# A change to a kernel

A Trainium2 kernel in raw Bass. Each change is traced through the code before it is run; then its result is given, and at the end why.

## The inputs

From the reference program:

~~~python
D_MODEL = 1024
BATCH = 1
SEQ = 256
DEPTH = 1
DEC_BATCH = 8
DEC_SEQ = 8
PAST_LEN = 2048
PAGE_SIZE = 128
MIX_WIDTH = D_MODEL
RET_WIDTH = MIX_WIDTH // 2
RET_HEADS = 4
RET_HEAD_DIM = RET_WIDTH // RET_HEADS
MLSTM_WIDTH = MIX_WIDTH - RET_WIDTH
MLSTM_HEADS = 4
MLSTM_HEAD_DIM = MLSTM_WIDTH // MLSTM_HEADS
CONV_WIDTH = 4
CHUNK = 128
ROPE_BASE = 10000.0
N_EXPERTS = 32
TOP_K = 4
D_FF = D_MODEL
SWIGLU_LIMIT = 7.0
SWIGLU_ALPHA = 1.702
EXPERT_BLOCK = 128
N_MOD = 6
EPS = 1e-6
PROJ_SIZES = (RET_WIDTH, RET_WIDTH, RET_WIDTH, RET_WIDTH, 2 * MLSTM_WIDTH, MLSTM_WIDTH, MLSTM_WIDTH, MLSTM_HEADS, MLSTM_HEADS)
PROJ_COLS = sum(PROJ_SIZES)
kernel_name = 'hybrid_retention_mlstm_moe_step'
_drawn_inputs = setup_inputs
def setup_inputs(seed: int = 0) -> dict:
    key = jax.random.key(seed)
    ks = iter(jax.random.split(key, 32))
    f32 = jnp.float32
    def nrm(shape, scale):
        return jax.random.normal(next(ks), shape, f32) * scale
    return {
        'x_prompt': nrm((BATCH, SEQ, D_MODEL), 1.0),
        'x_sample': nrm((DEC_BATCH, DEC_SEQ, D_MODEL), 1.0),
        'c_prompt': nrm((BATCH, D_MODEL), 1.0),
        'c_sample': nrm((DEC_BATCH, D_MODEL), 1.0),
        'state_ret': nrm((DEPTH, DEC_BATCH, RET_HEADS, RET_HEAD_DIM, RET_HEAD_DIM), 0.5),
        'state_mlstm_c': nrm((DEPTH, DEC_BATCH, MLSTM_HEADS, MLSTM_HEAD_DIM, MLSTM_HEAD_DIM), 0.5),
        'state_mlstm_n': nrm((DEPTH, DEC_BATCH, MLSTM_HEADS, MLSTM_HEAD_DIM), 0.5),
        'state_mlstm_m': nrm((DEPTH, DEC_BATCH, MLSTM_HEADS), 1.0),
        'state_conv': nrm((DEPTH, DEC_BATCH, CONV_WIDTH - 1, 2 * MLSTM_WIDTH), 1.0),
        'w_mod': nrm((DEPTH, D_MODEL, N_MOD * D_MODEL), 0.5 * D_MODEL ** -0.5),
        'b_mod': nrm((DEPTH, N_MOD * D_MODEL), 0.02),
        'g_mix': 1.0 + nrm((DEPTH, D_MODEL), 0.02),
        'g_ffn': 1.0 + nrm((DEPTH, D_MODEL), 0.02),
        'w_in': nrm((DEPTH, D_MODEL, PROJ_COLS), D_MODEL ** -0.5),
        'b_igate': nrm((DEPTH, MLSTM_HEADS), 0.1),
        'b_fgate': jnp.linspace(3.0, 6.0, MLSTM_HEADS, dtype=f32)[None, :] + nrm((DEPTH, MLSTM_HEADS), 0.1),
        'w_conv': nrm((DEPTH, CONV_WIDTH, 2 * MLSTM_WIDTH), CONV_WIDTH ** -0.5),
        'b_conv': nrm((DEPTH, 2 * MLSTM_WIDTH), 0.02),
        'g_ret': 1.0 + nrm((DEPTH, RET_HEADS, RET_HEAD_DIM), 0.02),
        'g_mlstm': 1.0 + nrm((DEPTH, MLSTM_HEADS, MLSTM_HEAD_DIM), 0.02),
        'w_out': nrm((DEPTH, MIX_WIDTH, D_MODEL), MIX_WIDTH ** -0.5),
        'w_router': nrm((DEPTH, D_MODEL, N_EXPERTS), D_MODEL ** -0.5),
        'b_router': nrm((DEPTH, N_EXPERTS), 0.01),
        'w_up': nrm((DEPTH, N_EXPERTS, D_MODEL, 2 * D_FF), D_MODEL ** -0.5),
        'b_up': nrm((DEPTH, N_EXPERTS, 2 * D_FF), 0.02),
        'w_down': nrm((DEPTH, N_EXPERTS, D_FF, D_MODEL), D_FF ** -0.5),
        'b_down': nrm((DEPTH, N_EXPERTS, D_MODEL), 0.02),
        'g_final': 1.0 + nrm((D_MODEL,), 0.02),
    }
def setup_inputs(seed=0):
    import zlib
    import numpy as np
    out = dict(_drawn_inputs(seed))
    spreads = {}
    factors = {'g_ffn': 3.414,
     'g_ret': 7.69,
     'g_mlstm': 8.0,
     'b_router': 5.831,
     'b_up': 8.0,
     'b_down': 33.583,
     'g_final': 9.349}
    for name, (base, spread) in spreads.items():
        noise = np.random.default_rng([zlib.crc32(name.encode()), seed]).standard_normal(out[name].shape)
        drawn = base * np.exp(spread * noise) if base else spread * noise
        out[name] = __import__('jax').numpy.asarray(drawn.astype(out[name].dtype))
    for name, factor in factors.items():
        out[name] = (out[name] * factor).astype(out[name].dtype)
    return out
~~~

## The kernel

This version passes the check below. Parts that the changes do not touch are left out, as marked.

~~~python
import numpy as np
import concourse.bass as bass
from concourse import mybir
from contextlib import ExitStack
D = 1024
KD = D // 128
SEQ, NSEQ, TS = 256, 8, 8
NTOK = SEQ + NSEQ * TS
NT = 3
ROWS = [128, 128, 64]
H = 4
HD = 128
# ... lines 13 to 54 left out
    t["slots"] = np.tile(np.arange(1, ROUNDS * 128 + 1, dtype=f), (128, 1))
# ... lines 56 to 64 left out
def build(nc, a):
# ... lines 66 to 71 left out
    with ctx:
        WORDS = 53200
        mem = ctx.enter_context(nc.sbuf_tensor("mem", [128, WORDS], F32))
# ... lines 75 to 127 left out
        nT = at(take(64), 2, 32)
        wg_off = take(KD * 8)
        wg = at(wg_off, KD, 8)
        ones_bf = at_bf(wg_off, 128)
        wr = at(take(KD * NE), KD, NE)
        selS_off = take(4 * 64)
        selS = at(selS_off, 4, 64); bsel_down = at_bf(selS_off, 128)
        pos = at(take(NT * 33), NT, 33)
        gate = at(take(NT * 33), NT, 33)
        route = at_bf(take(NT * NE // 2), NT, NE)
        brout = at(take(NE), NE)
        counts = at(take(35), 35)
        counts_i = mem[:, cursor[0]:cursor[0] + 35].bitcast(I32)
        take(35)
        hr = at(take(4), 4)
        mv2 = at(take(8), H, 2)
        top8 = at(take(24), NT, 8)
        idx8 = mem[:, cursor[0]:cursor[0] + 24].bitcast(U32).rearrange("p (t k) -> p t k", t=NT)
        take(24)
        idxf = at(take(24), NT, 8)
        nmax = at(take(4), 4)
        logit = at(take(96), NT, 32)
        pexp = at(take(96), NT, 32)
        ss = at(take(12), 12)
        halves = at(take(4), 4)
        rs = at(take(8), 8)
        B0 = cursor[0]
        o = B0
        hT = at(o, KD, NTOK)
        comb = at(o + 1280, 2, H, HD + 1)
        xg = at(o, KD, 128)
        Pg = at(o + 1024, NT, 128); G = at(o + 1408, NTOK)
        o += KD * NTOK
        modr = at(o, 12, 128)
        yd = at(o, 2, 512)
        gateA_p = at(o, D); gateA_s = at(o + D, 512)
        o += 1536
        modT = at(o, 48, 9); o += 432
        rk = at(o, NT, 512); rv = at(o + 1536, NT, 512); yfin = at(o, NT, D); prow = at(o + 1536, D)
        acc = yfin; o += 3072
        mo = at(o, NT, 512); rg = at(o + 1536, NT, 512); xin = at(o, NT, D)
        h2p = at_bf(o, 3, NT, D); o += 3072
        rq = at(o, NT, 512); crow = at(o, D)
        brow_late = at(o + 1024, 512); modr_late = at(o, 4, 128); nrm = at(o + 512, H, 128); o += 1536
        gateF_p = at(o, D); gateF_s = at(o + D, D)
        xpp = at(o, KD, 3 + SEQ); xps = at(o + KD * (3 + SEQ), KD, NSEQ, 3 + TS)
        o += KD * (3 + SEQ) + KD * NSEQ * (3 + TS)
        o5 = o
        qkT = at(o, KD, NTOK); o += KD * NTOK
        rT = at(o, KD, NTOK); xnT = rT; o += KD * NTOK
        x2 = at(o5, NT, D)
        lgT = at(o5 + 6144, NTOK)
        bias = at(o5 + 3072, 768)
        bias_parts = at_bf(o5 + 3840, 3, 768)
        gt_ = at(o5 + 3072, 2, 512); sg = at(o5 + 4096, 2, 512); li = at(o5 + 5120, 2, 512)
        actT = at(o5 + 6144, KD, 128); bparts = at_bf(o5 + 7168, 3 * D)
        gfin = li; yd_gated = sg; yd_last_gated = gt_
        yd_last = at(2 * SLOT, 2, 512); G_last = at(2 * SLOT + D, NTOK)
        assert o5 + 7168 + 1536 <= WORDS, o5 + 8704
        vaug = at(o, NT, H, HD + 1); o += NT * H * (HD + 1)
        Wm = at(o, NT, H, 128); o += 1536
        tmpA = at(o, H, 128); o += 512
        assert o <= WORDS, o
        o = 4 * SLOT
        S0_near = at(o, 2, NSEQ, HD + 1); brow = at(o, 512)
        o += 2 * NSEQ * (HD + 1)
        QM = at(o, 2, NSEQ, 72); QMF = at(o, 2, 576); o += 1152
        vmask0 = at(o, 2, 4, HD); convrow = at(o, D); lgTm = at(o, NTOK); o += 1024
        Cst = at(o, 2, H, HD + 1); gst = at(o, 4, 128); o += 2 * H * (HD + 1)
        sT = at(o, H, 128); cbuf = at(o, KD, 27); o += 512
        tmpB = at(o, H, 128); o += 512
        km = at(o, NT, 512); o += 1536
        gtok = at(o, NT, 8); o += 24
        nrow = at(o, 128); o += 128
        mlS = at(o, H, NSEQ); o += 32
        assert o <= 6 * SLOT, o
        def vmask(i):
            return vmask0[:, i % 2]
        def S0(i):
            return S0_near[:, i] if i < 2 else at(2 * SLOT + (i - 2) * NSEQ * (HD + 1), NSEQ, HD + 1)
# ... lines 208 to 213 stand in the diff
        def tmpA_v(n):
            return tmpA.rearrange("p h j -> p (h j)")[0:n, 0:H * n]
        sems = {}
        def S(name):
            if name not in sems:
                sems[name] = ctx.enter_context(nc.semaphore(name))
            return sems[name]
        loaded = [S(f"slot{c}_loaded") for c in range(4)]
        used = [S(f"slot{c}_used") for c in range(4)]
        UP, DOWN = 4, 4
        PIECES = UP + DOWN
        piece_in = [S(f"piece{c}_in") for c in range(PIECES)]
        piece_done = [S(f"piece{c}_done") for c in range(PIECES)]
        def up_slot(c, *shape):
            return at(c * SLOT, *shape)
        def down_slot(c, *shape):
            return at(4 * SLOT + c * SLOT // 2, *shape)
        def last_slot(c, *shape):
            return at(c * SLOT // 2, *shape)
        def dealt(k):
            return slice(256 * (k // 2) + k % 2, 256 * (k // 2) + 256, 2)
        def by_size(eng, count, f):
            if count is None:
                f(SIZES[3])
                return
            with eng.If(count <= SIZES[1]):
                with eng.If(count <= SIZES[0]):
                    f(SIZES[0])
                with eng.Else():
                    f(SIZES[1])
                eng.nop()
            with eng.Else():
                with eng.If(count <= SIZES[2]):
                    f(SIZES[2])
                with eng.Else():
                    f(SIZES[3])
                eng.nop()
        def flat(bank0, n):
            return psum[:, bank0:bank0 + -(-n // 512), :].rearrange("p b n -> p (b n)")[:, 0:n]
        def rows_of(t):
            return flat(2 if t < 2 else 6, D)
        def chained(eng, name):
            n = [0]
            def step(ins):
                n[0] += 1
                ins.then_inc(S(name), 1)
                eng.wait_ge(S(name), n[0])
            return step
        COL = {"rq": 0, "rk": 512, "rv": 1024, "rg": 1536, "mqk0": 2048, "mqk1": 2560, "mv": 3072, "mo": 3584}
        CH = (["mod0", "mod1", "mod2", "mod3", "mqk0", "mod4", "mqk1", "mod5", "rq", "mod10", "rk", "mod11",
               "mv", "rv", "rg", "mo", "mod6", "mod7", "mod8", "mod9", "out0", "out1"])
        NCH = len(CH)
        USES = [len(range(c, NCH, 4)) for c in range(4)]
        def chunk_source(name):
            if name.startswith("mod"):
                return a["mod_chunks"][int(name[3:])]
            if name.startswith("out"):
                return a["out_chunks"][int(name[3:])]
            return a["in_chunks"][COL[name] // 512]
        BANKS = 6
        OUTS = ["c", "mod0"] + [f"xnT{k}" for k in range(4)] + ["mod1"] + [f"xnT{k}" for k in range(4, KD)]
        OUTS += ["par", "nstate", "mod2", "modT0", "modT1", "mod3", "modT2", "modT3"]
        for n in range(4, 16):
            c = CH[n]
            if c.startswith("mod"):
                OUTS.append(c)
            elif c.startswith("mqk"):
                OUTS += [f"{c}_{m}" for m in range(4)]
                if c == "mqk1":
                    OUTS += ["gates", "gatesT"]
            else:
                OUTS += [f"{c}_{t}" for t in range(NT)]
                if c == "mv":
                    OUTS += [f"km{t}" for t in range(NT)] + ["conv0", "conv1"]
                if c == "rv":
                    OUTS += [f"rT{h}" for h in range(2 * H)]
                if c == "rg":
                    OUTS += ["gateA_s"]
        Q = {n: q for q, n in enumerate(OUTS)}
        NQ = len(OUTS)
# ... lines 294 to 301 left out
        def _(sp):
# ... lines 303 to 388 left out
            with sp.If(most > BIG_BLOCK):
# ... lines 390 to 396 left out
            with sp.Else():
# ... lines 398 to 405 left out
        def _(pe):
# ... lines 407 to 512 left out
            for n in range(4, 16):
# ... lines 514 to 520 left out
                if name.startswith("mqk"):
                    for m in range(4):
# ... lines 523 to 529 left out
                        if m == 3:
                            last.then_inc(used[n % 4], 1)
                            pe.wait_ge(used[n % 4], n // 4 + 1)
                            pe.nop().then_inc(S("projected"), 1)
                        else:
                            last.then_inc(S("projected"), 1)
                else:
                    for t in range(NT):
# ... lines 538 to 552 left out
                        if t == 2:
                            last.then_inc(used[n % 4], 1)
                            pe.wait_ge(used[n % 4], n // 4 + 1)
                            pe.nop().then_inc(S("projected"), 1)
# ... lines 557 to 792 left out
            pe.nop().then_inc(used[0], 1)
            out_product(2, 1)
            pe.wait_ge(S("outproj"), 6)
            pe.nop().then_inc(used[1], 1)
# ... lines 797 to 819 left out
            def gather(i, count, turned):
# ... lines 821 to 829 left out
                if turned is not None:
                    pe.wait_ge(S("actT_ready"), turned)
                if count is None:
                    products(128)
                    return
                with pe.If(count <= 64):
                    products(64)
                with pe.Else():
                    products(128)
            def up_products(slots, weights):
                if slots in (32, 96):
                    w = weights.rearrange("p (l n) -> p l n", l=2)
                    return [(psum[32 * q:32 * q + 32, g, :], slice(32 * g, 32 * g + 32), w[:, :, 256 * q:256 * q + 256])
                            for g in range(slots // 32) for q in range(4)]
                if slots == 64:
                    return [(psum[64 * q:64 * q + 64, lin, :], slice(0, 64),
                             weights[:, D * lin + 512 * q:D * lin + 512 * q + 512])
                            for lin in range(2) for q in range(2)]
                return [(psum[:, b, :], slice(0, 128), weights[:, 512 * b:512 * b + 512]) for b in range(4)]
            def up(ig, it, slots):
                pe.wait_ge(S("xg_ready"), ig + 1)
                for c in range(UP):
                    pe.wait_ge(piece_in[c], 16 * (it + 1))
                    for h in range(2):
                        for out, cols, moving in up_products(slots, up_slot(c, 2, 2 * D)[:, h, :]):
                            last = pe.matmul(out, xg[:, 2 * c + h, cols], moving, start=(c + h == 0), stop=False)
                    last.then_inc(piece_done[c], 1)
                pe.wait_ge(S("bsel_ready"), it + 1)
                for out, cols, moving in up_products(slots, bparts[:, 0:2 * D]):
                    last = pe.matmul(out, bsel[:, cols], moving, start=False, stop=True)
                last.then_inc(S("up_done"), 1)
            def turn_activations(it, slots):
                pe.wait_ge(S("act_ready"), it + 1)
                for j in range(KD * slots // 128):
                    last = pe.transpose(flat(4, D)[:, 128 * j:128 * j + 128],
                                        gt_.rearrange("p u (w i h) -> p u w h i", w=2, h=2)[:, j // 4, j // 2 % 2, j % 2, :],
                                        ident)
                last.then_inc(S("act_turned"), 1)
            def down(it, slots, end):
                home, place = (0, last_slot) if end else (UP, down_slot)
                tiles = 1 if slots == 96 else 128 // slots
                pieces = KD // tiles
                pe.wait_ge(S("actT_ready"), it + 2)
                pe.wait_ge(S("bsel_down_ready"), it + 1)
                for u in range(2):
                    pe.matmul(psum[0:slots, 6 + u, :], bsel_down[:, 0:slots],
                              bparts[:, 2 * D + 512 * u:2 * D + 512 * u + 512], start=True, stop=False)
                last = [None] * DOWN
                for j in range(pieces):
                    for u in range(2):
                        for q in range(tiles):
                            piece = q * pieces + j
                            c = piece // 2
                            if slots == 96:
                                turned = actT.rearrange("p j s -> p (j s)")[:, 0:8 * slots] \
                                    .rearrange("p (j s) -> p j s", j=KD)[:, piece, :]
                            else:
                                turned = actT[:, j, slots * q:slots * q + slots]
                            if last[c] is None:
                                if end:
                                    pe.wait_ge(S(f"last{c}_in"), 16)
                                else:
                                    pe.wait_ge(piece_in[UP + c], 16 * (it + 1))
                            last[c] = pe.matmul(psum[slots * q:slots * q + slots, 6 + u, :], turned,
                                                place(c, 2, D)[:, piece % 2, 512 * u:512 * u + 512],
                                                start=(j == 0 and q > 0), stop=(j == pieces - 1))
                for c in range(DOWN):
                    last[c].then_inc(piece_done[home + c], 1)
            def scatter(it, t):
                for u in range(2):
                    out = psum[:, (2, 0)[t] + u, :] if t < 2 else psum[64 * u:64 * u + 64, 3, :]
                    last = pe.matmul(out, G[:, tok(t)], yd[:, u, :], start=True, stop=True)
                last.then_inc(S("scattered"), 1)
            def turn_weights(n, bank):
                pe.wait_ge(S("Pg_ready"), n + 1)
                for t in range(NT):
                    rows = ROWS[t]
                    last = pe.transpose(psum[:, bank, tok(t)], Pg[0:rows, t, :], ident[0:rows, 0:rows])
                last.then_inc(S("Pg_turned"), 1)
            def expert(r, e, it, count, count_before, count_next):
                ig = r * (NE + 1) + e
                by_size(pe, count, lambda slots: up(ig, it, slots))
                gather(ig + 1, count_next, it + 1)
                pe.wait_ge(S("G_ready"), it + 1)
# ... lines 914 to 926 stand in the diff
                    with pe.If(e > 0):
                        by_size(pe, count_before, lambda slots: down(it - 1, slots, False))
                    with pe.Else():
                        pe.nop()
                pe.wait_ge(S("G_ready"), it + 2)
                pe.wait_ge(S("added"), 3 * it + 3 + CLEARED)
            def last_expert(its, count):
                turn_weights(its, 1)
                pe.wait_ge(S("y_copied"), its + 1)
                by_size(pe, count, lambda slots: down(its - 1, slots, True))
                pe.wait_ge(S("G_ready"), its + 1)
                for u in range(2):
                    pe.matmul(psum[64 * u:64 * u + 64, 0, :], G[:, tok(2)], yd[:, u, :], start=True, stop=False)
                pe.wait_ge(S("y_gated"), 2)
                for t in range(2):
                    for u in range(2):
                        pe.matmul(psum[:, 2 + 2 * t + u, :], G[:, tok(t)], yd_gated[:, u, :], start=True, stop=False)
                pe.wait_ge(S("G_ready"), its + 2)
                for u in range(2):
                    pe.wait_ge(S("y_copied"), its + 2 + u)
                    last = pe.matmul(psum[64 * u:64 * u + 64, 0, :], G_last[:, tok(2)], yd_last[:, u, :], start=False, stop=True)
                last.then_inc(S("last_scattered"), 1)
                pe.wait_ge(S("y_gated"), 4)
                for t in range(2):
                    for u in range(2):
                        last = pe.matmul(psum[:, 2 + 2 * t + u, :], G_last[:, tok(t)], yd_last_gated[:, u, :], start=False, stop=True)
                    last.then_inc(S("last_scattered"), 1)
            gather_first()
            pe.wait_ge(S("counts_ready"), 1)
            def count_at(i):
                where = slice(i, i + 1) if isinstance(i, int) else bass.ds(i, 1)
                return pe.value_load(counts_i[0:1, where], min_val=0, max_val=NTOK)
            with pe.Fori(0, NE) as e:
                expert(0, e, e, count_at(e + 1), count_at(e), count_at(e + 2))
            most = pe.value_load(counts_i[0:1, NE + 2:NE + 3], min_val=0, max_val=NTOK)
            with pe.If(most > BIG_BLOCK):
                for r in range(1, ROUNDS):
                    gather(r * (NE + 1), None, r * NE + 1)
                    expert(r, 0, r * NE, None, count_at(NE) if r == 1 else None, None)
                    with pe.Fori(1, NE) as e:
                        expert(r, e, r * NE + e, None, None, None)
                last_expert(NE * ROUNDS, None)
            with pe.Else():
                last_expert(NE, count_at(NE))
        @block.scalar
        def _(act):
            act.dma_start(xin[:, 0:2, :], a["x_prompt"][0].rearrange("(t p) d -> p t d", p=128)).then_inc(S("x_in"), 16)
            act.dma_start(xin[0:64, 2, :], a["x_sample"].rearrange("b t d -> (b t) d")).then_inc(S("x_in"), 16)
            act.dma_start(brow[0:12, :], a["b_mod"][0].rearrange("(n c) -> n c", n=12)).then_inc(S("brow_in"), 16)
            for dst, src in ((prow[0:4, :], a["w_conv"][0]), (prow[4:5, :], a["b_conv"]),
                             (prow[5:6, :], a["g_mix"]), (prow[6:7, :], a["g_ffn"]),
                             (prow[7:31, :], a["state_conv"][0].rearrange("b j n -> (b j) n")),
                             (prow[31:32, :], a["norm_gains"])):
                act.dma_start(dst, src).then_inc(S("params_in"), 16)
            act.dma_start(nrow[0:32, :], a["state_mlstm_n"][0].rearrange("b h d -> (b h) d")).then_inc(S("params_in"), 16)
            act.wait_ge(S("c_in"), 32)
            act.activation(crow[0:9, :], crow[0:9, :], ACT.Silu).then_inc(S("c_silu"), 1)
            def bank(q, n=128):
                return psum[0:n, q % BANKS, :]
            def evac(name, pairs):
                act.wait_ge(S("projected"), Q[name] + 1)
                for dst, src in pairs[:-1]:
                    act.copy(dst, src)
                act.copy(*pairs[-1]).then_inc(S("evacuated"), 1)
            def bq(name):
                return Q[name] % BANKS
            act.wait_ge(S("zeroed"), 1)
            evac("c", [(cT[:, :, 0:9], psum[:, 0, 0:256].rearrange("p (k c) -> p k c", k=KD)[:, :, 0:9])])
            def evac_mod(n):
                dst = gst[:, GATE_ROWS[n], :] if n in GATE_ROWS else modr[:, n, :]
                evac(f"mod{n}", [(dst, psum[:, bq(f"mod{n}"), 0:128])])
            def evac_modT(n):
                src = psum[:, bq(f"modT{n}"), 0:128].rearrange("p (t c) -> p t c", t=4)[:, :, 0:9]
                evac(f"modT{n}", [(modT[:, 4 * n:4 * n + 4, :], src)])
            act.wait_ge(S("x_in"), 32)
            junk = at(o5, D)
            for t in range(NT):
                if t:
                    act.wait_ge(S("squares"), t)
                act.activation(junk[0:ROWS[t], :], xin[0:ROWS[t], t, :], ACT.Square,
# ... lines 1007 to 1188 left out
            def copy_gathered(i, count):
# ... lines 1190 to 1193 left out
                if count is None:
                    copy(128)
                    return
                with act.If(count <= 64):
                    copy(64)
                with act.Else():
# ... lines 1200 to 1220 left out
            def copy_weights(it):
                act.wait_ge(S("Pg_turned"), it + 1)
                act.wait_ge(S("scattered"), 3 * it + 3)
                act.copy(G, psum[:, 2, 0:NTOK]).then_inc(S("G_ready"), 1)
            def take_up(ig, it, count, count_next):
                by_size(act, count, lambda slots: sigmoid(it, slots))
                copy_gathered(ig + 1, count_next)
            def expert(r, e, it, count, count_next):
                take_up(r * (NE + 1) + e, it, count, count_next)
                copy_weights(it)
                by_size(act, count, lambda slots: copy_turned(it, slots, True))
                act.copy(yd.rearrange("p u n -> p (u n)"), flat(6, D)).then_inc(S("y_copied"), 1)
            def last_expert(its):
                act.wait_ge(S("Pg_turned"), its + 1)
# ... lines 1235 to 1242 left out
            act.nop().then_inc(S("G_ready"), 1)
            act.nop().then_inc(S("actT_ready"), 1)
            act.nop().then_inc(S("y_copied"), 1)
# ... lines 1246 to 1250 left out
            count = count_at(1)
            take_up(0, 0, count, count_at(2))
            copy_weights(0)
            by_size(act, count, lambda slots: copy_turned(0, slots, False))
            act.nop().then_inc(S("y_copied"), 1)
# ... lines 1256 to 1258 left out
            with act.If(most > BIG_BLOCK):
# ... lines 1260 to 1264 left out
            with act.Else():
# ... lines 1266 to 1276 left out
        def _(pool):
# ... lines 1278 to 1395 left out
            with pool.If(most > BIG_BLOCK):
# ... lines 1397 to 1399 left out
            with pool.Else():
                pool.nop()
# ... lines 1402 to 1406 left out
        def _(dve):
# ... lines 1408 to 1681 left out
                dve.wait_ge(S("xn2_turned"), t + 1)
                src = flat(0, D).rearrange("p (k s) -> p k s", k=KD)
                if t < 2:
                    for k in range(KD):
                        last = TSC(hT[:, k, tok(t)], src[:, k, :], coefF[:, k, 0:1], modT[:, 24 + k, 0:1],
                                   ALU.mult, ALU.add)
                    last.then_inc(S("h2_ready"), 1)
                    return
                def seqs(v):
                    return v.rearrange("p k (b t) -> p k b t", b=NSEQ)
                def cols(v):
                    return v.unsqueeze(3).to_broadcast([128, KD, NSEQ, TS])
                dst = seqs(hT[:, :, SEQ:NTOK])
                step(TT(dst, seqs(src[:, :, 0:64]), cols(coefF[:, :, 1:9]), ALU.mult))
                TT(dst, dst, cols(modT[:, 24:32, 1:9]), ALU.add).then_inc(S("h2_ready"), 1)
            def leave_rest(t, part):
                n = ROWS[t]
                dve.wait_ge(S(f"part{part}"), t + 1)
                rest = yfin[0:n, t, :]
                if part == 0:
                    TT(rest, rows_of(t)[0:n], h2p[0:n, 0, t, :], ALU.subtract).then_inc(S("rest0"), 1)
                else:
                    TT(h2p[0:n, 2, t, :], rest, h2p[0:n, 1, t, :], ALU.subtract).then_inc(S("part2"), 1)
            def choose(t):
                n = ROWS[t]
                dve.wait_ge(S("logits"), t + 1)
                TT(logit[0:n, t, :], psum[0:n, 5, 32 * t:32 * t + 32], brout[0:n, :], ALU.add)\
                    .then_inc(S("logits_biased"), 1)
                dve.wait_ge(S("logits_biased"), t + 1)
                step(dve.max(top8[0:n, t, :], logit[0:n, t, :]))
                dve.max_index(idx8[0:n, t, :], top8[0:n, t, :], logit[0:n, t, :])
                last = TSC(nmax[0:n, t:t + 1], top8[0:n, t, 0:1], -1.0, None, ALU.mult)
                if t == NT - 1:
                    last.then_inc(S("softmax_in"), 1)
                    dve.wait_ge(S("softmax_in"), 1)
                else:
                    step(last)
                step(dve.tensor_copy(idxf[0:n, t, :], idx8[0:n, t, :]))
                for k in range(4):
                    if k == 0:
                        last = TSC(route[0:n, t, :], K("eidx")[0:n, :], idxf[0:n, t, 0:1], None, ALU.is_equal)
                    else:
                        last = STT(route[0:n, t, :], K("eidx")[0:n, :], idxf[0:n, t, k:k + 1], route[0:n, t, :],
                                   ALU.is_equal, ALU.add)
                    if k < 3:
                        step(last)
                last.then_inc(S("route_ready"), 1)
            def locate(t):
                n = ROWS[t]
                return TT(pos[0:n, t, 0:NE], psum[0:n, 5, 128 + 32 * t:160 + 32 * t], route[0:n, t, :], ALU.mult)
            residual(0, 0)
            residual(0, 1)
            normalise(0)
            residual(1, 0)
            modulate_tile(0)
            residual(1, 1)
            normalise(1)
            choose(0)
            leave_rest(0, 0)
            residual(2, 0)
            modulate_tile(1)
            residual(2, 1)
            leave_rest(0, 1)
            normalise(2)
            modulate_tile(2)
            choose(1)
            leave_rest(1, 0)
            choose(2)
            dve.wait_ge(S("route_ready"), NT)
            dve.wait_ge(S("places"), NT)
            for t in range(NT):
                last = locate(t)
            step(last)
            dve.wait_ge(S("P_zero"), 1)
            def one_hot(r, e, i):
                if not isinstance(i, int) or i > 0:
                    dve.wait_ge(S("gathered"), i)
                sl = K("slots")[:, bass.ds(r * 128, 128)] if not isinstance(r, int) else \
                    K("slots")[:, r * 128:r * 128 + 128]
                for t in range(NT):
                    n = ROWS[t]
                    last = TSC(P[0:n, t, :], sl[0:n, :], pos[0:n, t, bass.ds(e, 1)], None, ALU.is_equal)
                last.then_inc(S("P_ready"), 1)
            def weighted(r, e, slots):
                first = r * 128 if isinstance(r, int) else None
                sl = K("slots")[:, bass.ds(r * 128, 128)] if first is None else K("slots")[:, first:first + slots]
                for t in range(NT):
                    n = ROWS[t]
                    last = TSC(Pg[0:n, t, :].rearrange("p (q s) -> p q s", s=slots),
                               sl[0:n, :].unsqueeze(1).to_broadcast([n, 128 // slots, slots]),
                               pos[0:n, t, bass.ds(e, 1)], gate[0:n, t, bass.ds(e, 1)], ALU.is_equal, ALU.mult)
                last.then_inc(S("Pg_ready"), 1)
            def weights(r, e, count):
                by_size(dve, count, lambda slots: weighted(r, e, 128 if slots == 96 else slots))
            def swiglu(it, slots):
                n = 8 * slots
                g_, s_, l_ = (v.rearrange("p u n -> p (u n)")[:, 0:n] for v in (gt_, sg, li))
                gate_in = flat(0, n)
                lin_in = psum[:, 0, 256:512] if slots == 32 else flat(slots // 64, n)
                if slots == 96:
                    g_, s_, l_ = (v.rearrange("p (g n) -> p g n", g=3) for v in (g_, s_, l_))
                    gate_in = psum[:, 0:3, 0:256]
                    lin_in = psum[:, 0:3, 256:512]
                dve.wait_ge(S("up_done"), it + 1)
                TSC(g_, gate_in, 7.0, None, ALU.min).then_inc(S("gate_ready"), 1)
                TSC(l_, lin_in, 7.0, -7.0, ALU.min, ALU.max).then_inc(S("lin_clipped"), 1)
                dve.wait_ge(S("lin_clipped"), it + 1)
                dve.wait_ge(S("gate_ready"), it + 1)
                STT(l_, l_, 1.0, g_, ALU.add, ALU.mult).then_inc(S("lin_gated"), 1)
                dve.wait_ge(S("lin_gated"), it + 1)
                dve.wait_ge(S("sig_ready"), it + 1)
                TT(g_, l_, s_, ALU.mult).then_inc(S("act_ready"), 1)
            def expert(r, e, it, before, count, count_before):
# ... lines 1795 to 1801 stand in the diff
                    v = acc[:, t, :] if t < 2 else acc[:, 2, 0:512]
                    src = flat((2, 0, 3)[t], D if t < 2 else 512)
                    TT(v, v, src, ALU.add).then_inc(S("added"), 1)
                dve.wait_ge(S("added"), 3 * it + 3 + CLEARED)
            def finish(its):
                finish_step = chained(dve, "finish_step")
                dve.wait_ge(S("y_copied"), its + 1)
                for u in range(2):
                    TT(yd_gated[:, u, :], yd[:, u, :], gateF_p[:, 512 * u:512 * u + 512], ALU.mult)\
                        .then_inc(S("y_gated"), 1)
                finish_step(dve.tensor_copy(acc[0:64, 2, 512:D], acc[64:128, 2, 0:512]))
                for t in LAST_ORDER:
                    n = ROWS[t]
                    gate = gateF_p if t < 2 else gateF_s[0:64]
                    finish_step(TT(acc[0:n, t, :], acc[0:n, t, :], gate, ALU.mult))
                    finish_step(TT(x2[0:n, t, :], x2[0:n, t, :], acc[0:n, t, :], ALU.add))
                for c in range(DOWN):
                    dve.wait_ge(piece_done[c], its + 1)
                TT(yd_last_gated[:, 1, :], psum[:, 7, :], gateF_p[:, 512:D], ALU.mult).then_inc(S("y_gated"), 1)
                dve.wait_ge(S("y_copied"), its + 2)
                TT(yd_last_gated[:, 0, :], yd_last[:, 0, :], gateF_p[:, 0:512], ALU.mult).then_inc(S("y_gated"), 1)
                dve.wait_ge(S("last_scattered"), 1)
                for u in range(2):
                    cols = slice(512 * u, 512 * u + 512)
                    last = TT(acc[0:64, 2, cols], psum[64 * u:64 * u + 64, 0, :], gateF_s[0:64, cols], ALU.mult)
                finish_step(last)
                TT(x2[0:64, 2, :], x2[0:64, 2, :], acc[0:64, 2, :], ALU.add).then_inc(S("x3_ready"), 1)
                for t in range(2):
                    dve.wait_ge(S("last_scattered"), 2 + t)
                    TT(x2[:, t, :], x2[:, t, :], flat(2 + 2 * t, D), ALU.add).then_inc(S("x3_ready"), 1)
            one_hot(0, 0, 0)
            leave_rest(2, 0)
            leave_rest(1, 1)
            leave_rest(2, 1)
            dve.memset(counts[:, 0:1], 0.0)
            dve.memset(counts[:, NE + 1:NE + 2], 0.0)
            step(dve.tensor_copy(counts[:, 1:NE + 1], psum[:, 0, 0:32]))
            step(dve.reduce_max(counts[:, NE + 2:NE + 3], counts[:, 1:NE + 1], X))
            dve.tensor_copy(counts_i, counts).then_inc(S("counts_ready"), 1)
            dve.wait_ge(S("softmax_exp"), 1)
            for t in range(NT):
                n = ROWS[t]
                step(TT(pexp[0:n, t, :], pexp[0:n, t, :], route[0:n, t, :], ALU.mult))
                step(dve.reduce_sum(nmax[0:n, t:t + 1], pexp[0:n, t, :], X))
                step(dve.reciprocal(nmax[0:n, t:t + 1], nmax[0:n, t:t + 1]))
                step(TSC(gate[0:n, t, 0:NE], pexp[0:n, t, :], nmax[0:n, t:t + 1], None, ALU.mult))
            for part in range(3):
                dve.wait_ge(S(f"part{part}"), NT)
            dve.memset(acc, 0.0).then_inc(S("added"), 1)
            dve.wait_ge(S("added"), CLEARED)
            def count_at(i):
                where = slice(i, i + 1) if isinstance(i, int) else bass.ds(i, 1)
                return dve.value_load(counts_i[0:1, where], min_val=0, max_val=NTOK)
            one_hot(0, 1, 1)
# ... lines 1856 to 1862 stand in the diff
            with dve.If(most > BIG_BLOCK):
                for r in range(1, ROUNDS):
                    one_hot(r, 0, r * (NE + 1))
                    expert(r, 0, r * NE, (r - 1, NE - 1), None, count_at(NE) if r == 1 else None)
                    with dve.Fori(1, NE) as e:
                        expert(r, e, r * NE + e, (r, e - 1), None, None)
                weights(ROUNDS - 1, NE - 1, None)
                finish(NE * ROUNDS)
            with dve.Else():
                weights(0, NE - 1, count_at(NE))
                finish(NE)
            dve.wait_ge(S("gfin_in"), 16)
            for i, t in enumerate(LAST_ORDER):
                n = ROWS[t]
                dve.wait_ge(S("rstd3"), i + 1)
                STT(x2[0:n, t, :], x2[0:n, t, :], rs[0:n, t:t + 1], gfin.rearrange("p u n -> p (u n)")[0:n, :],
                    ALU.mult, ALU.mult).then_inc(S("y_final"), 1)
_OUTS = [("y_prompt", (1, SEQ, D)), ("y_sample", (NSEQ, TS, D)),
         ("ret_p", (1, 1, H, HD, HD)), ("c_p", (1, 1, H, HD, HD)), ("n_p", (1, 1, H, HD)), ("m_p", (1, 1, H)),
         ("conv_p", (1, 1, 3, D)),
         ("ret_s", (1, NSEQ, H, HD, HD)), ("c_s", (1, NSEQ, H, HD, HD)), ("n_s", (1, NSEQ, H, HD)),
         ("m_s", (1, NSEQ, H)), ("conv_s", (1, NSEQ, 3, D))]
def kernel(**inputs):
    import concourse.bacc as bacc
    from concourse.bass_utils import run_bass_kernel_spmd
    nc = bacc.Bacc("TRN2", target_bir_lowering=False, num_devices=1)
    arrays, aps = {}, {}
    def give(name, v):
        v = np.ascontiguousarray(v)
        arrays[f"in_{name}"] = v
        aps[name] = nc.dram_tensor(f"in_{name}", v.shape, mybir.dt.from_np(v.dtype), kind="ExternalInput").ap()
    for name, v in inputs.items():
        give(name, v)
    give("tables", np.concatenate(list(constant_tables().values()), axis=1))
    give("selectors", gate_selectors())
    w_in = np.asarray(inputs["w_in"])[0]
    def chunks(w):
        return w.reshape(KD, 128, -1, 512).transpose(2, 1, 0, 3).reshape(-1, 128, SLOT)
    give("mod_chunks", chunks(np.asarray(inputs["w_mod"])[0]))
    give("in_chunks", chunks(w_in[:, 0:4 * D]))
    give("out_chunks", chunks(np.asarray(inputs["w_out"])[0]))
    give("gate_cols", w_in[:, 4 * D:4 * D + 8].reshape(KD, 128, 8).transpose(1, 0, 2).reshape(128, KD * 8))
    give("norm_gains", np.concatenate([np.asarray(inputs["g_ret"])[0].reshape(1, -1),
                                       np.asarray(inputs["g_mlstm"])[0].reshape(1, -1)], axis=1))
    give("router_rows", np.asarray(inputs["w_router"])[0].reshape(KD, 128, NE).transpose(1, 0, 2).reshape(128, KD * NE))
    biases = np.concatenate([np.asarray(inputs["b_up"])[0], np.asarray(inputs["b_down"])[0]], axis=1)
    give("biases", biases.reshape(NE, 4, 768).transpose(1, 0, 2).reshape(128, 768))
    for name, shape in _OUTS:
        aps[name] = nc.dram_tensor(f"out_{name}", shape, mybir.dt.float32, kind="ExternalOutput").ap()
    aps["gate_rows"] = nc.dram_tensor("gate_rows", (32, 2 * D), mybir.dt.float32, kind="Internal").ap()
    build(nc, aps)
    r = run_bass_kernel_spmd(nc, [arrays], core_ids=[0])
    return tuple(r.results[0][f"out_{name}"] for name, _ in _OUTS)
~~~

## The check

Each version is built for the chip and then run in the instruction-level simulator with its race detector on. The run must end, and the outputs must be finite and agree with the reference within bounds. A version can fail by a data race, a semaphore race, a deadlock, NaN or inf, wrong values, a read of memory that it has not written, or a refusal by the build. The simulator fills memory that was never written with NaN and refuses most reads of bytes that still belong to an earlier tile. The race detector takes semaphore waits and drains, with what follows from them, as order. Queue order serves between TensorE's matmuls and transposes, except in the row-tile case below; on another engine it does not order a compute instruction's write after an earlier compute instruction's read, whatever the distance. It also counts as data races, when nothing orders them, two engines on one PSUM bank and 32-partition quadrant, reads included; two matmuls from different row tiles of one tiling mode into one bank and quadrant; and two Pool instructions in which different Q7 cores both read or both write the same 16 partitions, the cores being counted from each operand's start partition. A wait on an engine's compute instruction covers its earlier compute instructions. Most reads of SBUF or PSUM bytes last written under another tensor's name are refused, padding included.

## Change 1, to the kernel above

~~~diff
--- before.py
+++ after.py
@@ -208,6 +208,7 @@
         SMALL, STORES = 7, 6
         LAST_ORDER = (2, 0, 1)
         CLEARED = 1
+        BEHIND = 2
         SPLIT = [(0, 0), (1, 0), (0, 1), (2, 0), (1, 1), (0, 2), (2, 1), (1, 2), (2, 2)]
         def square_view(v, n):
             return v.rearrange("p h j -> p (h j)")[0:n, 0:H * n].rearrange("p (h j) -> p h j", h=H)
@@ -914,13 +915,27 @@
                 pe.wait_ge(S("y_copied"), it + 1)
                 pe.wait_ge(S("gate_ready"), it + 1)
                 pe.wait_ge(S("lin_clipped"), it + 1)
-                scatter(it, 0)
-                scatter(it, 1)
+                if count is None:
+                    scatter(it, 0)
+                    scatter(it, 1)
+                else:
+                    with pe.If(e >= BEHIND):
+                        scatter(it, 0)
+                        scatter(it, 1)
+                    with pe.Else():
+                        pe.nop().then_inc(S("scattered"), 1)
+                        pe.nop().then_inc(S("scattered"), 1)
                 pe.wait_ge(S("xg_ready"), ig + 2)
                 by_size(pe, count, lambda slots: turn_activations(it, slots))
                 pe.wait_ge(S("added"), 3 * it + 1 + CLEARED)
                 turn_weights(it, 2)
-                scatter(it, 2)
+                if count is None:
+                    scatter(it, 2)
+                else:
+                    with pe.If(e >= BEHIND):
+                        scatter(it, 2)
+                    with pe.Else():
+                        pe.nop().then_inc(S("scattered"), 1)
                 if count is None:
                     by_size(pe, count_before, lambda slots: down(it - 1, slots, False))
                 else:
@@ -1795,7 +1810,16 @@
                 one_hot(r, e + 1, r * (NE + 1) + e + 1)
                 weights(*before, count_before)
                 by_size(dve, count, lambda slots: swiglu(it, slots))
-                add_scattered(it)
+                if count is None:
+                    add_scattered(it)
+                else:
+                    with dve.If(e >= BEHIND):
+                        add_scattered(it)
+                    with dve.Else():
+                        no_addition()
+            def no_addition():
+                for t in range(NT):
+                    dve.nop().then_inc(S("added"), 1)
             def add_scattered(it):
                 for t in range(NT):
                     dve.wait_ge(S("scattered"), 3 * it + t + 1)
@@ -1856,7 +1880,7 @@
             count = count_at(1)
             weights(0, 0, count)
             by_size(dve, count, lambda slots: swiglu(0, slots))
-            add_scattered(0)
+            no_addition()
             with dve.Fori(1, NE) as e:
                 expert(0, e, e, (0, e - 1), count_at(e + 1), count_at(e))
             most = dve.value_load(counts_i[0:1, NE + 2:NE + 3], min_val=0, max_val=NTOK)
~~~

### Trace

Step 1. The diff, in order.
- Hunk 1 adds the Python constant `BEHIND = 2`.
- Hunk 2, PE `expert`: when `count` is not None, `scatter(it, 0)` and `scatter(it, 1)` run only for `e >= BEHIND`, else two nops increment `scattered`. `scatter(it, 2)`, after `turn_weights(it, 2)`, gets the same treatment. This touches G, yd, PSUM banks 0 to 3 and `scattered`.
- Hunk 3, DVE `expert`: `add_scattered` runs only for `e >= BEHIND`, else `no_addition()` gives three nops on `added`. This touches acc, PSUM banks 0, 2, 3, `added`, and the waits on `scattered`.
- Hunk 4: `add_scattered(0)` becomes `no_addition()` for iteration 0.

Step 2. Is the skipped work really zero? At trip it, PE runs `scatter(it, ·)` with the G that `turn_weights(it-1, 2)` produced and the yd that followed `down(it-2)`. At trip 0 `down` is skipped by `pe.If(e > 0)`, and ACT only gives a nop on `y_copied`. So trip 1 has no expert result in yd either. Trip 2 is the first with expert 0's result. Trips 0 and 1 contribute nothing, so BEHIND = 2 is the right number. `last_expert(32)` covers experts 30 and 31. Later rounds have `count` None and always scatter. The values agree.

Step 3. Semaphore totals. `scattered`: trip 0 gives 1, 2, 3 by nops, trip 1 gives 4, 5, 6, and trip 2 gives 7, 8, 9 by matmuls. ACT's `copy_weights(it)` waits for 3*it+3, which is 3, 6, 9. `added`: the memset gives 1, trip 0 brings 4, trip 1 brings 7, trip 2 brings 10. PE waits for 3*it+1+CLEARED, which is 2, 5, 8, and for 3*it+3+CLEARED, which is 4, 7, 10. All thresholds are reachable, so no deadlock shows here.

Step 4. A nop increment is no completion signal, by the Trainium skill's PSUM page: the sequencer waits only for dispatch of earlier instructions. So which waits on `added` or `scattered` carried data order? First the PSUM side. PE's `up(1)` rewrites banks 0 to 3 that `swiglu(0)` read. PE waits on `gate_ready` and `lin_clipped` outside the new If, and both increments sit on the reading TSCs. Bank 2 for `turn_weights(0, 2)` is covered by those same waits. ACT's read of bank 2 into G is covered by `pe.wait_ge(S("G_ready"), it + 2)`. The PSUM accesses stay ordered without `added`.

Step 5. gt_: `turn_activations(0)` reads it, and `swiglu(1)` rewrites it. `swiglu(1)` first waits for `up_done` at 2, which PE increments after those transposes in its order. Closed. acc: the memset is followed by a wait on `added` at CLEARED, and its first TT comes at trip 2. Closed.

Step 6. Now the waits removed from DVE. `add_scattered(it)` held `dve.wait_ge(S("scattered"), 3 * it + t + 1)`, ending with 3*it+3. In the old code that last increment came from `scatter(it, 2)`, a matmul behind `turn_weights(it, 2)` on PE. Matmuls complete in program order, so this wait also told DVE that the transposes reading Pg were done. What else guards Pg? `weighted` is
`TSC(Pg[0:n, t, :]..., ...)` then `last.then_inc(S("Pg_ready"), 1)`.
It has no wait on `Pg_turned`, and neither does `weights`.

Step 7. Trip 0 and trip 1 by hand on DVE. Before the loop: `one_hot(0, 1, 1)` waits for `gathered` at 1; `weights(0, 0, count)` writes Pg and brings `Pg_ready` to 1; `swiglu(0)` waits for `up_done` 1, `lin_clipped` 1, `gate_ready` 1, `lin_gated` 1, `sig_ready` 1, and its last TT gives `act_ready` 1; then three nops. Loop, e = 1: `one_hot(0, 2, 2)` waits for `gathered` at 2; then `weights(0, 0, ·)` writes all of Pg again.

PE, trip 0: `up(0)`, then `gather(1)`, then waits on G_ready, y_copied, gate_ready and lin_clipped, the nops, `xg_ready` 2, `turn_activations(0)`, `added` at 2, and then `turn_weights(0, 2)`, whose transposes read `Pg[0:rows, t, :]`.

Step 8. Does `gathered` at 2 close it? The body of `gather` is partly left out, but the call `gather(ig + 1, count_next, it + 1)` for index 1 stands before `turn_weights(0, 2)` in PE's program. The count for `one_hot` of index i is i: 1 for index 1, 2 for index 2, so `gathered` 2 stands for `gather(1)`; `gather(2)` belongs to PE's trip 1 and would give 3. A wait met by `gather(1)` says nothing about transposes issued later on PE. No closure there.

Step 9. Could another wait on DVE reach past `turn_weights(0, 2)`? Between the first and second writes of Pg, DVE waits on `up_done` 1, the swiglu chain and `gathered` 2. `sig_ready` 1 comes from ACT's sigmoid of trip 0, and `take_up` runs before `copy_weights(0)`, so it does not depend on `Pg_turned`. The `value_load` reads of counts wait on nothing printed. `no_addition` has no wait at all. The printed `Fori` is an engine's own loop, and no barrier is printed in it.

The other direction is open too: PE waits for `Pg_ready` at 1, which the first write alone meets. So the transposes of trip 0 and the second write are unordered either way. DVE can reach the write right after `swiglu(0)`, while PE must still do `turn_activations(0)`, which itself waits for `act_ready`. The overlap is near. That trip 1 writes the same weights for expert 0 does not make it ordered.

Step 10. The next trip repeats it. At e = 1 `no_addition()` runs again; at e = 2 DVE waits only for `gathered` at 3 and writes `weights(0, 1, ·)` into Pg, while `turn_weights(1, 2)` may still be reading expert 0's weights. There the contents differ, so wrong values could follow as well. From e = 2 on, `add_scattered` runs and its `scattered` wait at 9 orders the write of trip 3.

Step 11. The remaining places. Both PE and DVE enter the If with the loop's own `e`, as in `pe.If(e > 0)`. Nops on `scattered` come before any matmul increments it, and those on `added` come after the waited memset, so no increments overtake one another. G is read first at trip 2 behind `G_ready` 3. No new operand or buffer appears.

Step 12. Weighing. Counts, values and PSUM ordering hold. The removed `scattered` wait on DVE was the only printed order between PE's reads of Pg in `turn_weights(0, 2)` and DVE's next write of Pg. That pair is unordered on every schedule, and is met at trip 1, before any value can be compared. The forecast is a data race on Pg between VectorE's write and TensorE's read.

Verdict before the run: it fails with a data race (chance of passing: 5 in 100).

### Result

The version failed with a data race.

~~~text
RaceCondition: Single-core race (core 0)
WRITE(mem) without proper synchronization with prior op READ(mem) which is PE instruction #1402, but this WRITE is only synchronized with PE instructions through #1395.
Prior Instruction I-2382 :  PE Matmult wait:S[Pg_ready]>=R[PE_tmp_2164] out=[dt.float32@psum_set+1024:[[4096, 128], [1, 128]]] in=[dt.float32@mem_set+24576:[[53200, 128], [1, 128]], dt.float32@mem_set+30449:[[53200, 128], [1, 128]]] start_tensor_calc=True stop_tensor_calc=True is_transpose=True tile_size=(128, 128) tile_position=(0, 0) 
Current Instruction I-5407 : DVE TensorScalarPtr out=[dt.float32@mem_set+30449:[[53200, 128], [1, 128]]] in=[dt.float32@mem_set+26596:[[53200, 128], [1, 128]], dt.float32@mem_set:R[DVE_tmp_5412][[53200, 128], [1, 1]], dt.float32@mem_set:R[DVE_tmp_5418][[53200, 128], [1, 1]]] op0=AluOpType.is_equal reverse0=False op1=AluOpType.mult reverse1=False apply_transpose=False is_tensor_scalar_addr=False is_scalar_tensor_tensor=False is_tensor_tensor_scan=False negate_second_output=False 
~~~

## Trying a fix

Steps 6 to 9 found this: PE #1402, waiting on `Pg_ready`, reads Pg at mem 30449, and DVE's I-5407 rewrites it, synchronised only through #1395. The repair must order both skipped trips: `Pg_turned`, incremented by the transposes, supplies completion, waited for after the `added` nops.

~~~diff
--- before.py
+++ after.py
@@ -1817,8 +1817,9 @@
                         add_scattered(it)
                     with dve.Else():
-                        no_addition()
-            def no_addition():
+                        no_addition(it)
+            def no_addition(it):
                 for t in range(NT):
                     dve.nop().then_inc(S("added"), 1)
+                dve.wait_ge(S("Pg_turned"), it + 1)
             def add_scattered(it):
                 for t in range(NT):
@@ -1881,5 +1882,5 @@
             weights(0, 0, count)
             by_size(dve, count, lambda slots: swiglu(0, slots))
-            no_addition()
+            no_addition(0)
             with dve.Fori(1, NE) as e:
                 expert(0, e, e, (0, e - 1), count_at(e + 1), count_at(e))
~~~

`Pg_turned` reaches 1 and 2 on the last transposes of trips 0 and 1, so each following Pg write comes after the reads. PE needs `added` at 2 and 5 first; the nops precede the new wait, so no cycle arises. The next `Pg_turned` increment needs the next `Pg_ready`, which comes after the wait. Left-out code may still rely on `added` or `scattered` as a completion signal; that is the main remaining risk. Chance of passing: 86 in 100.

The patched version passed the check.

The run confirms, as far as the check reaches, that the pair is ordered and that no left-out line clashes with the patch; the patched version was not run on a chip. The patch cures the fault and keeps both skipped trips. The wait also holds the next trip's `one_hot`, which does not touch `Pg`. Just before `weights` in `expert`, with a count of `it`, is another place for the wait. The two `no_addition` calls were tested only together.

## Why change 1 failed

In the passing kernel, the third `scattered` increment of each trip sat on `scatter(it, 2)`, a matmul behind `turn_weights(it, 2)`; the wait in `add_scattered` therefore protected `Pg` too.

The message reports that this order is missing, and the Trainium skill's page "Trainium Architecture — The Big Picture" gives the rule: engines run in parallel and synchronise only through semaphores. A chip is exposed as well: at e = 2 the new contents are expert 1's while expert 0's may still be read (not run).

The trace in hindsight. The forecast was right, by the right cause; steps 6 to 9 decided it.

False, step 1: hunk 3 touches "PSUM banks 0, 2, 3"; `flat(0, D)` with D = 1024 spans two banks, so bank 1 belongs there too. Nothing rested on it.

Step 8's `gathered` counts rest partly on the left-out body of `gather`.

The failing run settles that nothing in the left-out lines orders the pair. The pass of the patched version bears out steps 2 to 5 on values, counts and the other buffers, as far as the check reaches. Step 10's wrong values remain not run.

To carry over. When a change skips a block that contains waits, list for each wait which accesses to other buffers it also covered, through the earlier instructions of the engine that raises it, and check the next accesses that conflict with them: a write after a read, any access after a write, and the pairs that the check also counts, such as two engines' reads on one PSUM bank and 32-partition quadrant.
